# A change to a kernel

A Trainium2 kernel in Tile. Each change is traced through the code before it is run; then its result is given, and at the end why.

## The inputs

From the reference program:

~~~python
D_MODEL = 1024
BATCH = 1
SEQ = 1024
DEPTH = 2
PLE_DIM = 256
HEAD_DIM = 64
DA_HEADS = 4
DA_V = 2 * HEAD_DIM
DA_QK = DA_HEADS * 2 * HEAD_DIM
DA_WIDTH = DA_HEADS * DA_V
MLA_HEADS = 8
MLA_NOPE = 64
MLA_ROPE = 32
MLA_V = 64
MLA_Q_RANK = 256
MLA_KV_RANK = 128
MLA_WIDTH = MLA_HEADS * MLA_V
SW_HEADS = 8
SW_KV_HEADS = 2
SW_GROUP = SW_HEADS // SW_KV_HEADS
SW_WINDOW = 128
SW_WIDTH = SW_HEADS * HEAD_DIM
N_BRANCHES = 3
REL_BUCKETS = 32
REL_MAX_DIST = 128
BIAS_HEADS = DA_HEADS + SW_HEADS
Q_BLOCK = 128
ROPE_THETA = 10000.0
EPS = 1e-6
NEG = -1e30
IN_SIZES = (DA_QK, DA_QK, DA_WIDTH, DA_WIDTH,
            MLA_Q_RANK, MLA_KV_RANK, MLA_ROPE, MLA_WIDTH,
            SW_HEADS * HEAD_DIM, SW_KV_HEADS * HEAD_DIM, SW_KV_HEADS * HEAD_DIM, SW_WIDTH,
            N_BRANCHES * D_MODEL)
IN_TOTAL = sum(IN_SIZES)
kernel_name = "hybrid_diffattn_mla_swa_gated_merge"
_drawn_inputs = setup_inputs
def setup_inputs(seed: int = 0) -> dict:
    key = jax.random.key(seed)
    ks = jax.random.split(key, 24)
    f32 = jnp.float32
    def nrm(k, shape, scale):
        return jax.random.normal(k, shape, f32) * scale
    def gain(k, shape):
        return 1.0 + 0.05 * jax.random.normal(k, shape, f32)
    start = jax.random.randint(ks[2], (BATCH, 1), 0, 4096, dtype=jnp.int32)
    positions = start + jnp.arange(SEQ, dtype=jnp.int32)[None, :]
    return {
        "x": nrm(ks[0], (BATCH, SEQ, D_MODEL), 1.0),
        "p": nrm(ks[1], (DEPTH, BATCH, SEQ, PLE_DIM), 1.0),
        "positions": positions,
        "rel_bias": nrm(ks[3], (REL_BUCKETS, BIAS_HEADS), 0.3),
        "norm_pre": gain(ks[4], (DEPTH, D_MODEL)),
        "norm_post": gain(ks[5], (DEPTH, D_MODEL)),
        "w_in": nrm(ks[6], (DEPTH, D_MODEL, IN_TOTAL), D_MODEL ** -0.5),
        "da_lambda": nrm(ks[7], (DEPTH, 4, HEAD_DIM), 0.1),
        "da_subln": gain(ks[8], (DEPTH, DA_V)),
        "mla_q_norm": gain(ks[9], (DEPTH, MLA_Q_RANK)),
        "mla_w_qb": nrm(ks[10], (DEPTH, MLA_Q_RANK, MLA_HEADS * (MLA_NOPE + MLA_ROPE)), MLA_Q_RANK ** -0.5),
        "mla_kv_norm": gain(ks[11], (DEPTH, MLA_KV_RANK)),
        "mla_w_kvb": nrm(ks[12], (DEPTH, MLA_KV_RANK, MLA_HEADS * (MLA_NOPE + MLA_V)), MLA_KV_RANK ** -0.5),
        "sw_sinks": nrm(ks[13], (DEPTH, SW_HEADS), 0.5),
        "w_br_a": nrm(ks[14], (DEPTH, DA_WIDTH, D_MODEL), DA_WIDTH ** -0.5),
        "w_br_b": nrm(ks[15], (DEPTH, MLA_WIDTH, D_MODEL), MLA_WIDTH ** -0.5),
        "w_br_c": nrm(ks[16], (DEPTH, SW_WIDTH, D_MODEL), SW_WIDTH ** -0.5),
        "w_out": nrm(ks[17], (DEPTH, D_MODEL, D_MODEL), D_MODEL ** -0.5),
        "w_ple_gate": nrm(ks[18], (DEPTH, D_MODEL, D_MODEL), D_MODEL ** -0.5),
        "w_ple_proj": nrm(ks[19], (DEPTH, PLE_DIM, D_MODEL), PLE_DIM ** -0.5),
    }
def setup_inputs(seed=0):
    import zlib
    import numpy as np
    out = dict(_drawn_inputs(seed))
    spreads = {}
    factors = {'mla_q_norm': 6.614, 'mla_kv_norm': 3.902, 'sw_sinks': 8.0}
    for name, (base, spread) in spreads.items():
        noise = np.random.default_rng([zlib.crc32(name.encode()), seed]).standard_normal(out[name].shape)
        drawn = base * np.exp(spread * noise) if base else spread * noise
        out[name] = __import__('jax').numpy.asarray(drawn.astype(out[name].dtype))
    for name, factor in factors.items():
        out[name] = (out[name] * factor).astype(out[name].dtype)
    return out
~~~

## The kernel

This version passes the check below. Parts that the changes do not touch are left out, as marked.

~~~python
import math
from contextlib import ExitStack
import numpy as np
import concourse.bacc as _bacc
import concourse.bass as bass
import concourse.tile as tile
from concourse import mybir
from concourse.bass_utils import run_bass_kernel_spmd
F32 = mybir.dt.float32
F32R = mybir.dt.float32r
I32 = mybir.dt.int32
AF = mybir.ActivationFunctionType
ALU = mybir.AluOpType
AX = mybir.AxisListType
P = 128
S = 1024
D = 1024
DEPTH = 2
KT = D // P
PLE = 256
NEG = -1e30
EPS = 1e-6
FILL = (3, 2, 2, 1, 1, 5, 3)
BANKS = dict(mm=3, av=1, sc=2, tr=2)
OFF = dict(aq=0, ak=512, av=1024, az=1536, bq=2048, bkv=2304, bkr=2432, bz=2464,
           cq=2976, ck=3488, cv=3616, cz=3744, g=4256)
ROPE_INV = (
# ... lines 28 to 31 left out
TWO_PI = (6.283203125, -1.7762184143066406e-05, -5.5631971918046474e-08, -4.298538521657624e-12)
POW20_MOD = (0.3369140625, -8.803496893960983e-05)
PI_BELOW = 3.1415925
MLA_SCALE = 96.0 ** -0.5
def t5_bucket(n):
    if n < 16:
        return n
    return min(16 + int(math.log(n / 16) / math.log(8.0) * 16), 31)
def consts_main():
    c = np.zeros((P, 260), np.float32)
    c[:, 0:128] = np.eye(P, dtype=np.float32)
    q, j = np.arange(P)[:, None], np.arange(P)[None, :]
    c[:, 128:256] = np.where(j > q, np.float32(NEG), np.float32(0.0))
    for p in range(P):
        c[p, 256] = np.float32(ROPE_INV[p % 16])
    return c
class Builder:
    def __init__(self, tc, ctx, io):
        self.tc, self.nc, self.ctx, self.io = tc, tc.nc, ctx, io
        self.n = 0
    def uid(self, s):
        self.n += 1
        return f"{s}_{self.n}"
    def pool(self, name, ctx=None, **kw):
        kw.setdefault("bufs", 1)
        return (ctx or self.ctx).enter_context(self.tc.tile_pool(name=self.uid(name), **kw))
    def copy(self, eng, out, in_, scale=None):
        nc = self.nc
        if eng == "a":
# ... lines 61 to 64 left out
        else:
# ... lines 66 to 68 left out
            else:
                e.tensor_scalar(out, in_, scale, None, ALU.mult)
    def split(self, H, L, src, he="a", le="v", scale=None):
        nc = self.nc
        self.copy(he, H, src, scale)
        h = H.bitcast(F32)
        if scale is None:
            (nc.vector if le == "v" else nc.gpsimd).tensor_tensor(L, src, h, ALU.subtract)
        else:
            nc.vector.scalar_tensor_tensor(L, src, scale, h, ALU.mult, ALU.subtract)
    def keep(self, ins):
        return self.tc.keep_in_program_order(ins)
    def mm(self, ps, terms):
        n = len(terms)
        for i, (w, x) in enumerate(terms):
            self.nc.tensor.matmul(ps, w, x, start=i == 0, stop=i == n - 1)
    def setup(self):
# ... lines 86 to 92 left out
        self.ones = cp.tile([P, P], F32, name="ones")
        nc.vector.memset(self.ones, 1.0)
        self.eps = cp.tile([P, 1], F32, name="eps")
        nc.vector.memset(self.eps, EPS)
        nc.scalar.activation(pe.tile([P, 1], F32, name="root"), self.eps, AF.Sqrt)
        self.x0 = [pe.tile([P, D], F32, tag="x", bufs=8, name=self.uid("x")) for _ in range(8)]
        self.pe = pe
        cm = cp.tile([P, 260], F32, name="cm")
        pre = [cp.tile([P, 8], F32, name=f"pre{l}") for l in range(DEPTH)]
        self.pi = cp.tile([P, P], I32, name="pi")
        self.tb = pe.tile([P, 32, 12], F32, name="tb")
        self.W0 = []
        def load_x(t):
            nc.sync.dma_start(self.x0[t], io["x"][0, t * P:(t + 1) * P, :])
# ... lines 107 to 124 left out
        self.ps = self.pool("psum", space=bass.MemoryType.PSUM)
        self.dr = self.pool("dram", space=bass.MemoryType.DRAM)
        self.xT_d = self.dr.tile([D, S], F32, name="xT_d")
        self.o_d = {(l, b): self.dr.tile([512, S], F32, name=f"o_d{l}{b}")
                    for l in range(DEPTH) for b in "abc"}
        self.g_d = self.dr.tile([3 * D, S], F32, name="g_d")
        self.z_d = {(l, b): self.dr.tile([512, S], F32, name=f"z_d{l}{b}")
                    for l in range(DEPTH) for b in "abc"}
        self.bias_d = self.dr.tile([P, 12 * 384], F32, name="bias_d")
        self.rope_d = self.dr.tile([3, 16, S], F32, name="rope_d")
        self.r_d = {(l, b): self.dr.tile([n, S], F32, name=f"r_d{l}{b}")
                    for l in range(DEPTH) for b, n in (("a", 4), ("b", 8), ("c", 8))}
        self.vecs = [{"pre": pre[l]} for l in range(DEPTH)]
    def setup_vecs(self):
        nc, io, cp = self.nc, self.io, self.cp
        for l in range(DEPTH):
# ... lines 141 to 144 left out
            for nm, src, k in (("subln", io["da_subln"][l], 1), ("qn", io["mla_q_norm"][l], 2),
                               ("kvn", io["mla_kv_norm"][l], 1), ("post", io["norm_post"][l], 8)):
                t = cp.tile([P, k], F32, name=f"{nm}{l}")
# ... lines 148 to 150 left out
    def setup_lambda(self, tp):
        nc, io = self.nc, self.io
        for l in range(DEPTH):
            lm = tp.tile([P, 4, 64], F32, tag="lm", name=f"lm{l}")
# ... lines 155 to 157 left out
            pr = tp.tile([P, 2, 64], F32, tag="pr", name=f"pr{l}")
            lv = lm.rearrange("p (a b) d -> p a b d", b=2)
            nc.gpsimd.tensor_tensor(pr, lv[:, :, 0, :], lv[:, :, 1, :], ALU.mult)
            sm = tp.tile([P, 2], F32, tag="sm", name=f"sm{l}")
# ... lines 162 to 164 left out
            nlam = self.cp.tile([P, 1], F32, name=f"nlam{l}")
# ... lines 166 to 168 left out
            sub = self.cp.tile([P, 1], F32, name=f"sub{l}")
            nc.gpsimd.tensor_scalar(sub, self.vecs[l]["subln"], 1.0 - lam_init, None, ALU.mult)
            self.vecs[l]["sub"] = sub
    def setup_bias(self, tp):
# ... lines 173 to 176 left out
        G = tp.tile([P, 12, 384], F32, name="G")
# ... lines 178 to 186 left out
    def setup_trig(self, tp):
        nc, pi = self.nc, self.pi
        ang, v, k, d1, d0, a1 = (tp.tile([P, P], F32, name=n) for n in
                                 ("ang", "vv", "kk", "d1", "d0", "a1"))
        V = nc.vector
        def rnd(out, in_, step):
            m = 1.5 * 2.0 ** 23 * step
            V.tensor_scalar(out, in_, m, None, ALU.add)
            V.tensor_scalar(out, out, m, None, ALU.subtract)
        def fold(x, dc):
            for d, c in dc:
                V.scalar_tensor_tensor(x, d, -TWO_PI[c], x, ALU.mult, ALU.add)
# ... lines 199 to 218 left out
        tr = tp.tile([P, 3, P], F32, name="trig")
        sn = tp.tile([P, 2, P], F32, name="sincos")
# ... lines 221 to 226 left out
        self.cosT = self.cp.tile([P, 8, 2, 16], F32, name="cosT")
        self.sinT = self.cp.tile([P, 8, 2, 16], F32, name="sinT")
# ... lines 229 to 240 left out
    def load_raw(self, src, pool=None, bufs=2, tag="w"):
        kt, n = src.shape[0] // P, src.shape[1]
        raw = (pool or self.w).tile([P, kt, n], F32, tag=tag + "r", bufs=bufs, name=self.uid("wr"))
        self.nc.sync.dma_start(raw, src.rearrange("(k p) n -> p k n", p=P))
        return raw
    def load_w(self, src, arr=None, le="v", pool=None, bufs=2, tag="w"):
        pool = pool or self.w
        kt, n = src.shape[0] // P, src.shape[1]
        raw = self.W0.pop(0) if self.W0 else self.load_raw(src, pool, bufs, tag)
        if arr is not None:
            return arr(raw)
        H = pool.tile([P, kt, n], F32R, tag=tag + "H", bufs=bufs, name=self.uid("wH"))
        L = pool.tile([P, kt, n], F32R, tag=tag + "L", bufs=bufs, name=self.uid("wL"))
        with self.tc.high_priority():
            self.split(H, L, raw, he="a", le=le)
        return H, L
    def psum(self, tag):
        return self.ps.tile([P, 512], F32, tag=tag, bufs=BANKS[tag],
                            name=self.uid(tag))
    def group(self, ps, kts, stat, mov):
        terms = []
        for kt in range(kts):
            sH, sL = stat(kt)
            mH, mL = mov(kt)
            terms += [(sH, mH), (sH, mL), (sL, mH)]
        n = len(terms)
        for i, (w, x) in enumerate(terms):
            self.nc.tensor.matmul(ps, w, x, start=i == 0, stop=i == n - 1)
            if i % 6 == 5:
                yield
    def unit(self, W, kts, rhs, evac, c0=0, halves=(0, 1), m=P, tag="mm"):
        H, L = W
        for hf in halves:
            ps = self.psum(tag)
            yield from self.group(ps[:m], kts, lambda kt: (H[:, kt, c0:c0 + m], L[:, kt, c0:c0 + m]),
                                  lambda kt: rhs[hf][kt])
            with self.tc.high_priority():
                evac(hf, ps)
            yield
    def big_tiles(self):
        return [[tuple(self.big.tile([P, 512], F32R, tag="big", bufs=32, name=self.uid("big"))
                       for _ in range(2)) for kt in range(KT)] for hf in range(2)]
    def win(self, l, c, n=P):
        return self.io["w_in"][l][:, c:c + n]
    def later(self, *gens, front=False):
        gens = list(gens)
        if front:
            i = 1 if self.fillers and self.fillers[0] is self.started else 0
            self.fillers[i:i] = gens
        else:
            self.fillers += gens
        return gens
    def fill(self, n):
        while n > 0 and self.fillers:
            self.started = self.fillers[0]
            try:
                next(self.fillers[0])
                n -= 1
            except StopIteration:
                self.fillers.pop(0)
    def drain(self, *gens):
        if self.fillers and self.fillers[0] is self.started and self.started not in gens:
            gens = (self.started, *gens)
        for g in gens:
            for _ in g:
                pass
            if g in self.fillers:
                self.fillers.remove(g)
    @staticmethod
    def by_halves(*units):
        for hf in range(2):
            for u in units:
                for _ in range(5):
                    next(u)
        for u in units:
            next(u, None)
    def weave(self, gen, n):
        for _ in gen:
            self.fill(n)
    def sq_add(self, pool, st, src, eng="g"):
        nc = self.nc
        if st is None:
            acc = pool.tile([P, 512], F32, tag="acc", bufs=2, name=self.uid("acc"))
            nc.scalar.activation(acc, src, AF.Square)
            return acc
        sq = pool.tile([P, 512], F32, tag="sq", bufs=2, name=self.uid("sq"))
        nc.scalar.activation(sq, src, AF.Square)
        (nc.gpsimd if eng == "g" else nc.vector).tensor_tensor(st, st, sq, ALU.add)
        return st
    def rstd(self, pool, acc, n):
        nc = self.nc
        ps = self.psum("tr")
        for t in range(4):
            self.nc.tensor.matmul(ps[:, t:t + 1], acc[:, t * P:(t + 1) * P], self.ones[:, 0:1],
                             start=True, stop=True)
        st = pool.tile([P, 4], F32, tag="rs", bufs=2, name=self.uid("rs"))
        nc.scalar.activation(st, ps[:, 0:4], AF.Sqrt, bias=self.eps, scale=1.0 / n)
        nc.vector.reciprocal(st, st)
        dg = pool.tile([P, 4, P], F32, tag="dg", bufs=1, name=self.uid("dg"))
        rs = self.psum("tr")
        for t in range(4):
            nc.vector.tensor_scalar(dg[:, t], self.ident, st[:, t:t + 1], None, ALU.mult)
        for t in range(4):
            self.nc.tensor.matmul(rs[:, t * P:(t + 1) * P], self.ones, dg[:, t], start=True, stop=True)
        return rs
    def norm_split(self, pool, x, w, rs, H, L, he="a", le="v"):
        nc = self.nc
        m = pool.tile([P, 512], F32, tag="m", bufs=2, name=self.uid("m"))
        nc.vector.scalar_tensor_tensor(m, x, w, rs, ALU.mult, ALU.mult)
        self.split(H, L, m, he, le)
    def entry(self):
        nc = self.nc
        w = self.vecs[0]["pre"]
        self.hT = self.big_tiles()
        pl = self.pe
        for hf in range(2):
            xs = self.x0[hf * 4:hf * 4 + 4]
            for x in xs:
                sq = pl.tile([P, D], F32, tag="xsq", bufs=1, name=self.uid("xsq"))
                st = pl.tile([P, 2], F32, tag="xst", bufs=4, name=self.uid("xst"))
                nc.scalar.activation(sq, x, AF.Square, accum_out=st[:, 0:1])
                nc.scalar.activation(st[:, 0:1], st[:, 0:1], AF.Sqrt, bias=self.eps, scale=1.0 / D)
                nc.vector.reciprocal(st[:, 1:2], st[:, 0:1])
                nc.vector.tensor_scalar(x, x, st[:, 1:2], None, ALU.mult)
            for kt in range(KT):
                ps = self.psum("sc" if kt % 2 else "tr")
                for t in range(4):
                    self.nc.tensor.transpose(ps[:, t * P:(t + 1) * P], xs[t][:, kt * P:(kt + 1) * P],
                                        self.ident)
                H, L = self.hT[hf][kt]
                wk = w[:, kt:kt + 1]
                nc.scalar.activation(H, ps, AF.Copy, scale=wk)
                nc.vector.scalar_tensor_tensor(L, ps, wk, H.bitcast(F32), ALU.mult, ALU.subtract)
    def z_unit(self, l, b, j):
        W = self.load_w(self.win(l, OFF[b + "z"] + j * P))
        def evac(hf, ps):
            st = self.zp.tile([P, 512], F32, tag="zs", bufs=2, name=self.uid("zs"))
            self.copy("a", st, ps)
            self.nc.sync.dma_start(
                self.z_d[l, b][j * P:(j + 1) * P, hf * 512:(hf + 1) * 512], st)
        yield from self.unit(W, KT, self.hT, evac)
    def g_unit(self, l, bi, j):
        W = self.load_w(self.win(l, OFF["g"] + bi * D + j * P))
        def evac(hf, ps):
            st = self.zp.tile([P, 512], F32, tag="zs", bufs=2, name=self.uid("zs"))
            self.copy("a", st, ps)
            r0 = bi * D + j * P
            self.nc.sync.dma_start(self.g_d[r0:r0 + P, hf * 512:(hf + 1) * 512], st)
        yield from self.unit(W, KT, self.hT, evac)
    def stack_q(self, pool, l, c, tiles):
        W = self.load_w(self.win(l, c))
        def evac(hf, ps):
            sl = slice(hf * 512, hf * 512 + 512)
            for m in range(2):
                self.split(tiles[m][0:64, sl], tiles[m][64:128, sl], ps[m * 64:m * 64 + 64], scale=0.125)
        yield from self.unit(W, KT, self.hT, evac)
    def stack_k(self, pool, l, c, tiles, swapped):
        W = self.load_w(self.win(l, c))
        def evac(hf, ps):
            sl = slice(hf * 512, hf * 512 + 512)
            for m in range(2):
                self.split(tiles[m][0:64, sl], tiles[m][64:128, sl], ps[m * 64:m * 64 + 64])
                self.nc.sync.dma_start(swapped[m][0:64, sl].bitcast(F32), tiles[m][64:128, sl].bitcast(F32))
                self.nc.sync.dma_start(swapped[m][64:128, sl].bitcast(F32), tiles[m][0:64, sl].bitcast(F32))
        yield from self.unit(W, KT, self.hT, evac)
    def v_unit(self, pool, l, c, put):
        W = self.load_w(self.win(l, c))
        def evac(hf, ps):
            vT = pool.tile([P, 512], F32, tag="vT", bufs=1, name=self.uid("vT"))
            self.copy("a", vT, ps)
            tr = self.psum("tr")
            for t in range(4):
                self.nc.tensor.transpose(tr[:, t * P:(t + 1) * P], vT[:, t * P:(t + 1) * P], self.ident)
            put(hf, tr.rearrange("p (t d) -> p t d", t=4))
        yield from self.unit(W, KT, self.hT, evac)
    def put_rows(self, pool, l, b, R):
        n = R.shape[1]
        tr = self.psum("tr")
        self.nc.tensor.transpose(tr[:n, 0:P], R, self.ident)
        rt = self.zp.tile([n, P], F32, tag="rt", name=self.uid("rt"))
        self.nc.vector.tensor_copy(rt, tr[:n, 0:P])
        self.nc.sync.dma_start(self.r_d[l, b].rearrange("h (i p) -> (h i) p", p=P), rt)
    def wt_tiles(self, pool, bufs=2):
        return tuple(pool.tile([P, 512], F32R, tag=t, bufs=bufs, name=self.uid(t)) for t in ("wtH", "wtL"))
    def diag_tiles(self, pool):
        self.diag = [tuple(pool.tile([P, 512], F32R, name=self.uid("wd")) for _ in range(2))
                     for _ in range(2)]
        for t in self.diag:
            for x in t:
                self.nc.gpsimd.memset(x[:, 0:P].bitcast(F32), 0.0)
    def sw(self, l):
        nc = self.nc
        with ExitStack() as ctx:
            pl = self.pool("sw", ctx)
            sink = pl.tile([P, 8], F32, name=self.uid("sink"))
            nc.gpsimd.dma_start(sink, self.io["sw_sinks"][l:l + 1, :].to_broadcast([P, 8]))
            bias = pl.tile([P, 8, 256], F32, name=self.uid("swb"))
            nc.gpsimd.dma_start(bias, self.bias_ap(4, 8))
            pe = self.pool("swe", ctx, side="right")
            kA = [pe.tile([P, S], F32R, name=self.uid("kA")) for _ in range(2)]
            qs = [pe.tile([P, S], F32R, name=self.uid("q")) for _ in range(2)]
            kB = [pl.tile([P, S], F32R, name=self.uid("kB")) for _ in range(2)]
            qs += [pl.tile([P, S], F32R, name=self.uid("q")) for _ in range(6)]
            Vp = pl.tile([P, 2, 2, 4, P], F32R, name=self.uid("Vp"))
            self.sums = pl.tile([P, 8, 8], F32, name=self.uid("sums"))
            R = pl.tile([P, 8, 8], F32, name=self.uid("R"))
            def put(hf, tr):
                for g in range(2):
                    self.split(Vp[:, g, hf, :, 0:64], Vp[:, g, hf, :, 64:128],
                               tr[:, :, g * 64:(g + 1) * 64])
            self.by_halves(self.stack_k(pl, l, OFF["ck"], kA, kB),
                           self.stack_q(pl, l, OFF["cq"], qs[0:2]))
            self.drain(self.stack_q(pl, l, OFF["cq"] + P, qs[2:4]))
            self.drain(self.v_unit(pl, l, OFF["cv"], put))
            rest = self.later(self.stack_q(pl, l, OFF["cq"] + 2 * P, qs[4:6]),
                              self.stack_q(pl, l, OFF["cq"] + 3 * P, qs[6:8]), front=True)
            late = None
            for g in range(2):
                if g == 1:
                    self.drain(*rest)
                    if not l:
                        self.setup_vecs()
                        self.setup_lambda(pl)
                        self.setup_trig(pl)
                for i in range(8):
                    t = self.sw_tile(l, pl, g, i, bias, sink, qs, kA[g], kB[g], Vp)
                    next(t)
                    self.fill(FILL[0])
                    if late:
                        next(late, None)
                    late = t
            self.fill(FILL[0])
            next(late, None)
            nc.vector.reciprocal(R, self.sums)
            self.put_rows(pl, l, "c", R.rearrange("p h i -> p (h i)"))
            self.fill(FILL[5])
    def sw_tile(self, l, pl, g, i, bias, sink, qs, kA, kB, Vp):
        nc = self.nc
        v = self.vecs[l]
        k0 = 0 if i else P
        w = 256 - k0
        nk = w // P
        pss, mx = [], pl.tile([P, 4], F32, tag="mx", bufs=4, name=self.uid("mx"))
        for c in range(2):
            ps = self.psum("sc").rearrange("p (h k) -> p h k", h=2)
            for hh in range(2):
                q = qs[g * 4 + c * 2 + hh][:, i * P:(i + 1) * P]
                sl = slice((i - 1) * P + k0, (i + 1) * P)
                self.mm(ps[:, hh, k0:], [(q, kA[:, sl]), (q, kB[:, sl])])
            h0 = g * 4 + c * 2
            nc.vector.tensor_tensor(ps[:, :, k0:], ps[:, :, k0:], bias[:, h0:h0 + 2, k0:], ALU.add)
            nc.vector.tensor_reduce(mx[:, 2 * c:2 * c + 2], ps[:, :, k0:], AX.X, ALU.max)
            pss.append(ps)
        sk = sink[:, g * 4:g * 4 + 4]
        st = pl.tile([P, 3, 4], F32, tag="st", bufs=4, name=self.uid("st"))
        nm, sm, es = st[:, 0], st[:, 1], st[:, 2]
        nc.vector.tensor_tensor(mx, mx, sk, ALU.max)
        nc.vector.tensor_scalar(nm, mx, -1.0, None, ALU.mult)
        nc.vector.tensor_tensor(es, sk, mx, ALU.subtract)
        nc.scalar.activation(es, es, AF.Exp)
        e = pl.tile([P, 4, 256], F32, tag="e", bufs=3, name=self.uid("e"))
        for h in range(4):
            nc.scalar.activation(e[:, h, k0:], pss[h // 2][:, h % 2, k0:], AF.Exp,
                                 bias=nm[:, h:h + 1], accum_out=sm[:, h:h + 1])
        nc.vector.tensor_tensor(self.sums[:, g * 4:g * 4 + 4, i], sm, es, ALU.add)
        yield
        terms = []
        for kk in range(nk):
            tr = self.psum("tr")
            for h in range(4):
                self.nc.tensor.transpose(tr[:, h * P:(h + 1) * P], e[:, h, k0 + kk * P:k0 + (kk + 1) * P],
                                    self.ident)
            H, L = self.wt_tiles(pl, 3)
            self.split(H, L, tr)
            t = i - nk + 1 + kk
            vp = Vp[:, g, t // 4, t % 4, :]
            terms += [(vp, H), (vp, L)]
        av = self.psum("sc" if i % 2 else "av")
        self.mm(av, terms)
        o = self.fold_halves(pl, av, 512)
        nc.sync.dma_start(
            self.o_d[l, "c"][g * 256:(g + 1) * 256, i * P:(i + 1) * P].rearrange("(h d) q -> d h q", d=64),
            o.rearrange("p (h q) -> p h q", h=4))
    def fold_halves(self, pl, av, n):
        lo = self.zp.tile([64, n], F32, tag="o", bufs=2, name=self.uid("lo"))
        self.copy("a", lo, av[64:128, :n])
        self.nc.vector.tensor_tensor(lo, av[0:64, :n], lo, ALU.add)
        return lo
    def bias_ap(self, h0, n):
        b = self.bias_d
        return bass.AP(tensor=b.tensor, offset=b.offset + h0 * 384 + 127,
                       ap=[[12 * 384 - 1, P], [384, n], [1, 256]])
    @staticmethod
    def chunks(n):
        if n <= 512:
            return [(0, n)]
        a = max(n - 512, 256)
        return [(0, a), (a, n - a)]
    def rows(self, pl, n, terms, near, sums):
        nc = self.nc
        ch = self.chunks(n)
        st = pl.tile([P, 2], F32, tag="st", bufs=8, name=self.uid("st"))
        pss = []
        for c, (k0, w) in enumerate(ch):
            ps = self.psum("sc")
            self.mm(ps[:, :w], [(q, k[:, k0:k0 + w]) for q, k in terms])
            near(ps, k0, w)
            nc.vector.tensor_reduce(st[:, c:c + 1], ps[:, :w], AX.X, ALU.max, negate=len(ch) == 1)
            pss.append(ps)
        if len(ch) == 2:
            nc.vector.tensor_reduce(st[:, 0:1], st[:, 0:2], AX.X, ALU.max, negate=True)
        e = pl.tile([P, S], F32, tag="e", bufs=4, name=self.uid("e"))
        for c, (k0, w) in enumerate(ch):
            nc.scalar.activation(e[:, k0:k0 + w], pss[c][:, :w], AF.Exp, bias=st[:, 0:1],
                                 accum_out=sums[:, c:c + 1])
        return e
    def weighted(self, pl, ws, b, vterms):
        nc = self.nc
        terms = []
        av = self.av = self.psum("av")
        self.square_sums(av)
        def add(last):
            for i, (w, x) in enumerate(terms):
                self.nc.tensor.matmul(av[:, 0:256], w, x, start=self.first and not i,
                            stop=last and i == len(terms) - 1)
            self.first = self.first and not terms
            terms.clear()
        self.first = True
        for kp in range(b + 1):
            tr = self.psum("tr")
            if kp == b:
                self.diag.reverse()
            H, L = self.diag[0] if kp == b else self.wt_tiles(pl)
            for a in range(2):
                kt = 2 * kp + 1 - a
                for q in range(2):
                    if kt <= 2 * b + q:
                        self.nc.tensor.transpose(tr[:, (2 * a + q) * P:(2 * a + q + 1) * P],
                                       ws[q][:, kt * P:(kt + 1) * P], self.ident)
            z = P if kp == b else 0
            self.split(H[:, z:], L[:, z:], tr[:, z:])
            add(False)
            for a in (1, 0):
                kt = 2 * kp + 1 - a
                terms += vterms(kt, H[:, a * 256:(a + 1) * 256], L[:, a * 256:(a + 1) * 256])
            yield
        add(True)
    def square_sums(self, ps):
        if self.squares:
            sq, ms = self.squares
            for q in range(2):
                self.nc.tensor.matmul(ps[:, 256 + q:257 + q], sq[:, q * P:(q + 1) * P],
                                      self.ones[:, 0:1], start=True, stop=True)
            self.nc.vector.tensor_copy(ms, ps[:, 256:258])
            self.squares = None
    def da(self, l):
        nc = self.nc
        v = self.vecs[l]
        with ExitStack() as ctx:
            pl = self.pool("da", ctx)
            bias = pl.tile([P, 4, 256], F32, name=self.uid("dab"))
            nc.sync.dma_start(bias, self.bias_ap(0, 4))
            heads = []
            self.diag_tiles(pl)
            s0 = pl.tile([P, 4, 8], F32, name=self.uid("s0"))
            ms = pl.tile([P, 4, 8], F32, name=self.uid("ms"))
            self.s0, self.ms = s0, ms
            def prep(h):
                t = {}
                for nm in ("q", "kA", "kB"):
                    t[nm] = [pl.tile([P, S], F32R, tag=f"{nm}{m}", bufs=2, name=self.uid(nm))
                             for m in range(2)]
                for nm in ("VH", "VL"):
                    t[nm] = pl.tile([P, 8, P], F32R, tag=nm, bufs=2, name=self.uid(nm))
                def put(hf, tr):
                    sl = slice(hf * 4, hf * 4 + 4)
                    self.split(t["VH"][:, sl], t["VL"][:, sl], tr)
                heads.append(t)
                return (self.stack_k(pl, l, OFF["ak"] + h * P, t["kA"], t["kB"]),
                        self.stack_q(pl, l, OFF["aq"] + h * P, t["q"]),
                        self.v_unit(pl, l, OFF["av"] + h * P, put))
            for g in prep(0):
                self.weave(g, 1)
            late = iter(())
            for h in range(4):
                nxt = []
                for b in range(4):
                    late = self.da_block(l, pl, h, b, heads[h], bias, late)
                    if not b and h < 3:
                        nxt = self.later(*prep(h + 1), front=True)
                self.drain(*nxt)
            self.weave(late, FILL[1])
            self.square_sums(self.psum("av"))
            f = lambda t: t.rearrange("p h i -> p (h i)")
            s0, ms = f(s0), f(ms)
            nc.vector.reciprocal(s0, s0)
            nc.vector.tensor_tensor(ms, ms, s0, ALU.mult)
            nc.vector.tensor_tensor(ms, ms, s0, ALU.mult)
            nc.scalar.activation(ms, ms, AF.Sqrt, bias=self.eps, scale=1.0 / P)
            nc.vector.reciprocal(ms, ms)
            nc.vector.tensor_tensor(ms, ms, s0, ALU.mult)
            self.put_rows(pl, l, "a", ms)
            self.fill(FILL[6])
    def da_block(self, l, pl, h, b, t, bias, late):
        nc = self.nc
        nlam = self.vecs[l]["nlam"]
        ws = []
        for i in (2 * b, 2 * b + 1):
            n = (i + 1) * P
            es = []
            def near(ps, k0, w):
                a = max(n - 256, k0)
                if a < k0 + w:
                    nc.vector.tensor_tensor(ps[:, a - k0:w], ps[:, a - k0:w],
                                            bias[:, h, a - n + 256:k0 + w - n + 256], ALU.add)
            sm = pl.tile([P, 6], F32, tag="sm", bufs=4, name=self.uid("sm"))
            for m in range(2):
                q = t["q"][m][:, i * P:(i + 1) * P]
                es.append(self.rows(pl, n, [(q, t["kA"][m]), (q, t["kB"][m])], near,
                                    sm[:, 2 * m:2 * m + 2]))
                if not m:
                    next(late, None)
                    self.fill(FILL[2])
            e0, e1 = es
            s0 = self.s0[:, h, i:i + 1]
            if n > 512:
                nc.vector.tensor_tensor(s0, sm[:, 0:1], sm[:, 1:2], ALU.add)
                nc.vector.tensor_tensor(sm[:, 2:3], sm[:, 2:3], sm[:, 3:4], ALU.add)
            else:
                nc.gpsimd.tensor_copy(s0, sm[:, 0:1])
            nc.vector.reciprocal(sm[:, 4:5], sm[:, 2:3])
            nc.vector.scalar_tensor_tensor(sm[:, 5:6], sm[:, 4:5], nlam, s0, ALU.mult, ALU.mult)
            nc.vector.scalar_tensor_tensor(
                e0[:, :n], e1[:, :n], sm[:, 5:6], e0[:, :n], ALU.mult, ALU.add)
            ws.append(e0)
            next(late, None)
            self.fill(FILL[1])
        self.weave(late, FILL[2])
        def vterms(kt, H, L):
            return [(t["VH"][:, kt], H), (t["VH"][:, kt], L), (t["VL"][:, kt], H)]
        def rest():
            yield from self.weighted(pl, ws, b, vterms)
            o = self.zp.tile([P, 256], F32, tag="o", bufs=2, name=self.uid("o"))
            av = self.av
            self.copy("a", o, av[:, :256])
            sq = pl.tile([P, 256], F32, tag="sq", bufs=2, name=self.uid("sq"))
            nc.scalar.activation(sq, av[:, :256], AF.Square)
            self.squares = sq, self.ms[:, h, 2 * b:2 * b + 2]
            nc.sync.dma_start(self.o_d[l, "a"][h * P:(h + 1) * P, b * 256:(b + 1) * 256], o)
        return rest()
    def mla(self, l):
        nc, io = self.nc, self.io
        v = self.vecs[l]
        with ExitStack() as ctx:
            pl = self.pool("mla", ctx)
            kH = [pl.tile([P, S], F32R, name=self.uid("kH")) for _ in range(2)]
            kL = [pl.tile([P, S], F32R, name=self.uid("kL")) for _ in range(2)]
            cq = [[tuple(pl.tile([P, 512], F32R, name=self.uid("cq")) for _ in range(2))
                   for _ in range(2)] for _ in range(2)]
            ckv = [[tuple(pl.tile([P, 512], F32R, name=self.uid("ckv")) for _ in range(2))]
                   for _ in range(2)]
            tq = pl.tile([P, S], F32, name=self.uid("tq"))
            nc.gpsimd.memset(tq[0:64], MLA_SCALE)
            for c, r0 in ((2, 64), (2, 80), (0, 96), (1, 112)):
                nc.sync.dma_start(tq[r0:r0 + 16], self.rope_d[c])
            pq = pl
            with ExitStack() as c2:
                self.mla_entry(l, self.pool("mlan", c2), kH, kL, cq, ckv)
            pl = self.pool("mlah", ctx)
            self.diag_tiles(pl)
            heads = {}
            sums = pl.tile([P, 8, 8, 2], F32, name=self.uid("sums"))
            nc.gpsimd.memset(sums, 0.0)
            self.sums = sums
            def prep(h):
                def arr(raw):
                    H = self.w.tile([P, 2, P], F32R, tag="wH", bufs=2, name=self.uid("wH"))
                    L = self.w.tile([P, 2, P], F32R, tag="wL", bufs=2, name=self.uid("wL"))
                    with self.tc.high_priority():
                        for d0, s0, n in ((0, 0, 96), (96, 80, 16), (112, 64, 16)):
                            self.split(H[:, :, d0:d0 + n], L[:, :, d0:d0 + n], raw[:, :, s0:s0 + n])
                    return H, L
                W = self.load_w(io["mla_w_qb"][l][:, h * 96:(h + 1) * 96], arr)
                qH, qL = (pq.tile([P, S], F32R, tag=t, bufs=2, name=self.uid(t)) for t in ("qH", "qL"))
                def evac_q(hf, ps):
                    sl = slice(hf * 512, hf * 512 + 512)
                    m = pq.tile([P, 512], F32, tag="m", bufs=1, name=self.uid("m"))
                    nc.vector.tensor_tensor(m, ps, tq[:, sl], ALU.mult)
                    self.split(qH[:, sl], qL[:, sl], m)
                yield from self.unit(W, 2, cq, evac_q)
                heads.setdefault(h, {})["q"] = qH, qL
            def prep_kv(h):
                u = h % 2
                vp = pl.tile([P, 8, P], F32R, tag="vp", bufs=2, name=self.uid("vp"))
                def evac_kv(hf, ps):
                    sl = slice(hf * 512, hf * 512 + 512)
                    vT = pl.tile([P, 512], F32, tag="vT", name=self.uid("vT"))
                    self.copy("a", vT, ps)
                    self.split(kH[u][0:64, sl], kL[u][0:64, sl], vT[0:64], le="g")
                    tr = self.psum("tr")
                    for t in range(4):
                        self.nc.tensor.transpose(tr[:, t * 64:(t + 1) * 64], vT[64:128, t * P:(t + 1) * P],
                                            self.ident[64:128, 64:128])
                    t4 = slice(hf * 4, hf * 4 + 4)
                    self.split(vp[:, t4, 0:64], vp[:, t4, 64:128],
                               tr[:, 0:256].rearrange("p (t d) -> p t d", t=4))
                W = self.load_w(io["mla_w_kvb"][l][:, h * P:(h + 1) * P])
                yield from self.unit(W, 1, ckv, evac_kv)
                heads.setdefault(h, {}).update(k=(kH[u], kL[u]), vp=vp)
            self.weave(prep(0), 2)
            self.weave(prep_kv(0), 2)
            late = iter(())
            for h in range(8):
                nxt = []
                for b in range(4):
                    late = self.mla_block(l, pl, h, b, late=late, **heads[h])
                    if b == 1 and h < 7:
                        nxt += self.later(prep(h + 1), front=True)
                    if b == 2 and h < 7:
                        nxt += self.later(prep_kv(h + 1), front=True)
                self.drain(*nxt)
            self.weave(late, FILL[3])
            R = pl.tile([P, 8, 8], F32, name=self.uid("R"))
            nc.vector.tensor_tensor(R, sums[:, :, :, 0], sums[:, :, :, 1], ALU.add)
            nc.vector.reciprocal(R, R)
            self.put_rows(pl, l, "b", R.rearrange("p h i -> p (h i)"))
    def mla_entry(self, l, p2, kH, kL, cq, ckv):
        nc = self.nc
        v = self.vecs[l]
        N = 416
        WH = p2.tile([P, KT, N], F32R, name=self.uid("WH"))
        WL = p2.tile([P, KT, N], F32R, name=self.uid("WL"))
        for c in range(4):
            sl = slice(2 * c, 2 * c + 2)
            raw = self.w.tile([P, 2, N], F32, tag="wr", bufs=2, name=self.uid("wr"))
# ... lines 776 to 779 left out
        for hf in range(2):
            raws = []
            st = p2.tile([P, 2, 4], F32, tag="st", bufs=2, name=self.uid("st"))
            for t in range(4):
# ... lines 784 to 788 left out
                r = p2.tile([P, 512], F32, tag="raw", bufs=5, name=self.uid("raw"))
                nc.vector.tensor_copy(r[:, :N], ps[:, :N])
                sq = p2.tile([P, 256], F32, tag="sq", bufs=2, name=self.uid("sq"))
# ... lines 792 to 795 left out
                rot = p2.tile([P, 2, 32], F32, tag="rot", bufs=2, name=self.uid("rot"))
# ... lines 797 to 810 left out
            for j in range(4):
# ... lines 812 to 814 left out
                if j < 3:
                    H, L = cq[hf][j] if j < 2 else ckv[hf][0]
# ... lines 817 to 819 left out
                else:
                    sl = slice(hf * 512, hf * 512 + 512)
                    for u in range(2):
                        self.split(kH[u][64:128, sl], kL[u][64:128, sl], tr[64:128])
    def mla_block(self, l, pl, h, b, q, k, vp, late):
        nc = self.nc
        ws = []
        for i in (2 * b, 2 * b + 1):
            n = (i + 1) * P
            def near(ps, k0, w):
                if k0 + w == n:
                    nc.vector.tensor_tensor(ps[:, w - P:w], ps[:, w - P:w], self.cmask, ALU.add)
# ... lines 832 to 837 left out
        def vterms(kt, H, L):
            return [(vp[:, kt], H), (vp[:, kt], L)]
        def rest():
            yield from self.weighted(pl, ws, b, vterms)
            o = self.fold_halves(pl, self.av, 256)
            nc.sync.dma_start(self.o_d[l, "b"][h * 64:(h + 1) * 64, b * 256:(b + 1) * 256], o)
        return rest()
    def merge(self, l):
        nc, io = self.nc, self.io
        v = self.vecs[l]
        with ExitStack() as ctx:
            pl = self.pool("merge", ctx)
            y = [[pl.tile([P, 512], F32, name=self.uid("y")) for _ in range(KT)] for _ in range(2)]
            while self.fillers:
                self.drain(self.fillers[0])
            for bi, b in enumerate("abc"):
                if b == "b":
                    og = [[tuple(self.big.tile([P, 512], F32R, tag="big", bufs=32, name=self.uid("og"))
                                 for _ in range(2)) for _ in range(4)] for _ in range(2)]
                else:
                    og = [[tuple(pl.tile([P, 512], F32R, tag=t, bufs=8, name=self.uid(t))
# ... lines 859 to 864 left out
                for j in range(KT):
                    if j % 2 == 0:
                        W = self.load_w(io["w_br_" + b][l][:, j * P:(j + 2) * P])
                    r0 = bi * D + j * P
                    s = pl.tile([P, S], F32, tag="sig", bufs=4, name=self.uid("sig"))
                    nc.sync.dma_start(s, self.g_d[r0:r0 + P, :])
                    nc.scalar.activation(s, s, AF.Sigmoid)
                    def evac(hf, ps):
                        yy, sh = y[hf][j], s[:, hf * 512:(hf + 1) * 512]
                        if b == "a":
                            nc.vector.tensor_tensor(yy, ps, sh, ALU.mult)
                            return
                        nc.vector.tensor_tensor(sh, ps, sh, ALU.mult)
                        if b == "b":
                            nc.gpsimd.tensor_tensor(yy, sh, yy, ALU.add)
                        else:
                            nc.vector.tensor_tensor(yy, sh, yy, ALU.add)
                            self.split(*self.yT[hf][j], yy)
# ... lines 883 to 885 left out
    def gated(self, l, pl, b, hf, j, out):
        nc = self.nc
        src = (slice(j * P, (j + 1) * P), slice(hf * 512, (hf + 1) * 512))
        o = pl.tile([P, 512], F32, tag="o", bufs=3, name=self.uid("o"))
        z = pl.tile([P, 512], F32, tag="z", bufs=3, name=self.uid("z"))
        nc.sync.dma_start(o, self.o_d[l, b][src])
        nc.sync.dma_start(z, self.z_d[l, b][src])
        rb = pl.tile([P, 512], F32, tag="rb", bufs=3, name=self.uid("rb"))
# ... lines 894 to 898 left out
        sg = pl.tile([P, 512], F32, tag="sg", bufs=3, name=self.uid("sg"))
# ... lines 900 to 907 left out
    def tail(self, l):
        nc, io = self.nc, self.io
        v = self.vecs[l]
        with ExitStack() as ctx:
            pl = self.pool("tail", ctx)
            pT = [[tuple(pl.tile([P, 512], F32R, name=self.uid("pT")) for _ in range(2))
                   for _ in range(2)] for _ in range(2)]
            def load_p(hf):
                pt = pl.tile([P, 4, PLE], F32, tag="pt", name=self.uid("pt"))
                nc.sync.dma_start(
                    pt, io["p"][l, 0, hf * 512:(hf + 1) * 512, :].rearrange("(t p) d -> p t d", p=P))
                for kt in range(2):
                    tr = self.psum("tr")
                    for t in range(4):
                        self.nc.tensor.transpose(tr[:, t * P:(t + 1) * P], pt[:, t, kt * P:(kt + 1) * P],
                                            self.ident)
                    self.split(*pT[hf][kt], tr)
            xn = [[pl.tile([P, 512], F32, name=self.uid("xn")) for _ in range(KT)] for _ in range(2)]
# ... lines 926 to 928 left out
            for hf in range(2):
                acc, xs = None, []
                if not l:
                    for t in range(4):
                        x = px.tile([P, D], F32, tag="x", bufs=4, name=self.uid("x"))
# ... lines 934 to 936 left out
                for j in range(KT):
                    W = self.load_w(io["w_out"][l][:, j * P:(j + 1) * P], le="v")
                    def evac(h_, ps):
                        nonlocal acc
                        nc.vector.tensor_copy(xn[hf][j], ps)
                        acc = self.sq_add(pl, acc, ps, "v" if j == KT - 1 else "g")
# ... lines 943 to 946 left out
                for j in range(KT):
                    x = xn[hf][j]
                    if l:
                        xo = px.tile([P, 512], F32, tag="xo", bufs=3, name=self.uid("xo"))
# ... lines 951 to 965 left out
            def put_out(hf, j):
                for t in range(4):
                    tr = self.psum("tr")
                    for kk in range(4):
                        self.nc.tensor.transpose(tr[:, kk * P:(kk + 1) * P],
                                       xn[hf][j + kk][:, t * P:(t + 1) * P], self.ident)
                    ot = pl.tile([P, 512], F32, tag="ot", bufs=4, name=self.uid("ot"))
                    self.copy("av"[t % 2], ot, tr)
                    r0 = hf * 512 + t * P
                    nc.sync.dma_start(io["out"][r0:r0 + P, j * P:(j + 4) * P], ot)
                    yield
            for hf in range(2):
                acc = None
                for j in range(KT):
                    if j % 4 == 0:
                        Wp = self.load_w(io["w_ple_proj"][l][:, j * P:(j + 4) * P], pool=pl, tag="p", bufs=1)
                    W = self.load_w(io["w_ple_gate"][l][:, j * P:(j + 1) * P], le="v")
                    x = xn[hf][j]
                    sg = pl.tile([P, 512], F32, tag="sg", bufs=2, name=self.uid("sg"))
                    def evac_p(h_, ps):
                        self.pp = ps
                    def evac_g(h_, ps):
                        nc.scalar.activation(sg, ps, AF.Sigmoid)
# ... lines 989 to 1025 left out
def program(tc, **io):
    with ExitStack() as ctx:
        Builder(tc, ctx, io).build()
NAMES = ("x", "p", "positions", "rel_bias", "norm_pre", "norm_post", "w_in", "da_lambda", "da_subln",
         "mla_q_norm", "mla_w_qb", "mla_kv_norm", "mla_w_kvb", "sw_sinks", "w_br_a", "w_br_b", "w_br_c",
         "w_out", "w_ple_gate", "w_ple_proj")
def kernel(**inputs):
    arrays = {n: np.ascontiguousarray(np.asarray(inputs[n])) for n in NAMES}
    arrays["cm"] = consts_main()
    nc = _bacc.Bacc("TRN2", target_bir_lowering=False, num_devices=1)
    io = {n: nc.dram_tensor(n, a.shape, mybir.dt.from_np(a.dtype), kind="ExternalInput").ap()
          for n, a in arrays.items()}
    io["out"] = nc.dram_tensor("out_0_dram", (S, D), F32, kind="ExternalOutput").ap()
    with tile.TileContext(nc) as tc:
        program(tc, **io)
    r = run_bass_kernel_spmd(nc, [arrays], core_ids=[0])
    return r.results[0]["out_0_dram"].reshape(1, S, D)
~~~

## The check

Each version is built for the chip and then run in the instruction-level simulator with its race detector on. The run must end, and the outputs must be finite and agree with the reference within bounds. A version can fail by a data race, a semaphore race, a deadlock, NaN or inf, wrong values, a read of memory that it has not written, or a refusal by the build. The simulator fills memory that was never written with NaN and refuses most reads of bytes that still belong to an earlier tile. Tile gives a tile its slot at its first write; tiles of one tag take their slots in the order in which the code first writes them, while other ready work may be reordered; a deadlock over slots is found when the kernel is built. The race detector takes semaphore waits and drains, with what follows from them, as order. Queue order serves between TensorE's matmuls and transposes, except in the row-tile case below; on another engine it does not order a compute instruction's write after an earlier compute instruction's read, whatever the distance. It also counts as data races, when nothing orders them, two engines on one PSUM bank and 32-partition quadrant, reads included; two matmuls from different row tiles of one tiling mode into one bank and quadrant; and two Pool instructions in which different Q7 cores both read or both write the same 16 partitions, the cores being counted from each operand's start partition. A wait on an engine's compute instruction covers its earlier compute instructions. Most reads of SBUF or PSUM bytes last written under another tensor's name are refused, padding included.

## Change 1, to the kernel above

~~~diff
--- before.py
+++ after.py
@@ -403,6 +403,23 @@
                 self.nc.sync.dma_start(swapped[m][0:64, sl].bitcast(F32), tiles[m][64:128, sl].bitcast(F32))
                 self.nc.sync.dma_start(swapped[m][64:128, sl].bitcast(F32), tiles[m][0:64, sl].bitcast(F32))
         yield from self.unit(W, KT, self.hT, evac)
+    def rows_q(self, pool, l, c, tiles):
+        W = self.load_w(self.win(l, c))
+        def evac(hf, ps):
+            sl = slice(hf * 512, hf * 512 + 512)
+            for m in range(2):
+                a, b = slice(m * 64, m * 64 + 64), slice(64 - m * 64, 128 - m * 64)
+                self.split(tiles[m][a, sl], tiles[m][b, sl], ps[a], scale=0.125)
+        yield from self.unit(W, KT, self.hT, evac)
+    def rows_k(self, pool, l, c, tiles, low):
+        W = self.load_w(self.win(l, c))
+        def evac(hf, ps):
+            sl = slice(hf * 512, hf * 512 + 512)
+            for m in range(2):
+                a, b = slice(m * 64, m * 64 + 64), slice(64 - m * 64, 128 - m * 64)
+                self.split(tiles[m][a, sl], low[a, sl], ps[a])
+                self.nc.sync.dma_start(tiles[m][b, sl].bitcast(F32), tiles[m][a, sl].bitcast(F32))
+        yield from self.unit(W, KT, self.hT, evac)
     def v_unit(self, pool, l, c, put):
         W = self.load_w(self.win(l, c))
         def evac(hf, ps):
@@ -554,6 +571,42 @@
             nc.scalar.activation(e[:, k0:k0 + w], pss[c][:, :w], AF.Exp, bias=st[:, 0:1],
                                  accum_out=sums[:, c:c + 1])
         return e
+    def two(self, pss, qs, ks, low, at=(0, 1)):
+        nc = self.nc
+        for ps, q, k in zip(pss, qs, ks):
+            nc.tensor.matmul(ps, q, k, start=True, stop=False)
+        for ps, q, m in zip(pss, qs, at):
+            a = slice(m * 64, m * 64 + 64)
+            nc.tensor.matmul(ps, q[a], low[a], start=False, stop=True)
+    def two_rows(self, pl, n, qs, kA, kL, near, sums):
+        nc = self.nc
+        ch = [(0, n)]
+        if n > 512:
+            b = max(n - 512, 256)
+            ch = [(0, n - b), (n - b, b)]
+        w = ch[0][1]
+        pss = [[self.psum("sc")] for _ in range(2)]
+        sts = [pl.tile([P, 2], F32, tag="st", bufs=8, name=self.uid("st")) for _ in range(2)]
+        self.two([p[0][:, :w] for p in pss], qs, [x[:, :w] for x in kA], kL[:, :w])
+        for m in range(2):
+            near(pss[m][0], 0, w)
+            nc.vector.tensor_reduce(sts[m][:, 0:1], pss[m][0][:, :w], AX.X, ALU.max, negate=len(ch) == 1)
+        for m in range(2):
+            st = sts[m]
+            if len(ch) == 2:
+                k0, w1 = ch[1]
+                ps = self.psum("sc")
+                a = slice(m * 64, m * 64 + 64)
+                self.mm(ps[:, :w1], [(qs[m], kA[m][:, k0:n]), (qs[m][a], kL[a, k0:n])])
+                near(ps, k0, w1)
+                nc.vector.tensor_reduce(st[:, 1:2], ps[:, :w1], AX.X, ALU.max)
+                nc.vector.tensor_reduce(st[:, 0:1], st[:, 0:2], AX.X, ALU.max, negate=True)
+                pss[m].append(ps)
+            e = pl.tile([P, S], F32, tag="e", bufs=4, name=self.uid("e"))
+            for c, (k0, w) in enumerate(ch):
+                nc.scalar.activation(e[:, k0:k0 + w], pss[m][c][:, :w], AF.Exp, bias=st[:, 0:1],
+                                     accum_out=sums[m][:, c:c + 1])
+            yield e
     def weighted(self, pl, ws, b, vterms):
         nc = self.nc
         terms = []
@@ -607,17 +660,18 @@
             self.s0, self.ms = s0, ms
             def prep(h):
                 t = {}
-                for nm in ("q", "kA", "kB"):
+                for nm in ("q", "kA"):
                     t[nm] = [pl.tile([P, S], F32R, tag=f"{nm}{m}", bufs=2, name=self.uid(nm))
                              for m in range(2)]
+                t["kL"] = pl.tile([P, S], F32R, tag="kL", bufs=2, name=self.uid("kL"))
                 for nm in ("VH", "VL"):
                     t[nm] = pl.tile([P, 8, P], F32R, tag=nm, bufs=2, name=self.uid(nm))
                 def put(hf, tr):
                     sl = slice(hf * 4, hf * 4 + 4)
                     self.split(t["VH"][:, sl], t["VL"][:, sl], tr)
                 heads.append(t)
-                return (self.stack_k(pl, l, OFF["ak"] + h * P, t["kA"], t["kB"]),
-                        self.stack_q(pl, l, OFF["aq"] + h * P, t["q"]),
+                return (self.rows_k(pl, l, OFF["ak"] + h * P, t["kA"], t["kL"]),
+                        self.rows_q(pl, l, OFF["aq"] + h * P, t["q"]),
                         self.v_unit(pl, l, OFF["av"] + h * P, put))
             for g in prep(0):
                 self.weave(g, 1)
@@ -654,13 +708,12 @@
                     nc.vector.tensor_tensor(ps[:, a - k0:w], ps[:, a - k0:w],
                                             bias[:, h, a - n + 256:k0 + w - n + 256], ALU.add)
             sm = pl.tile([P, 6], F32, tag="sm", bufs=4, name=self.uid("sm"))
-            for m in range(2):
-                q = t["q"][m][:, i * P:(i + 1) * P]
-                es.append(self.rows(pl, n, [(q, t["kA"][m]), (q, t["kB"][m])], near,
-                                    sm[:, 2 * m:2 * m + 2]))
-                if not m:
-                    next(late, None)
-                    self.fill(FILL[2])
+            two = self.two_rows(pl, n, [x[:, i * P:(i + 1) * P] for x in t["q"]], t["kA"], t["kL"],
+                                near, [sm[:, 0:2], sm[:, 2:4]])
+            es.append(next(two))
+            next(late, None)
+            self.fill(FILL[2])
+            es.append(next(two))
             e0, e1 = es
             s0 = self.s0[:, h, i:i + 1]
             if n > 512:
~~~

### Trace

1. Hunks, in order.
 - `rows_q`: writes `tiles[m]` `[P, S]` with H at partitions `a` and L at `b`. For m=0, a=0:64 and b=64:128; for m=1, the reverse.
 - `rows_k`: writes H to `tiles[m][a]`, L to the shared `low[a]`, and copies H to `tiles[m][b]` by one DMA.
 - `two`: four matmuls over two PSUM tiles, the last two on 64 rows.
 - `two_rows`: replaces `rows` in `da`. It touches tag `sc` (PSUM), tag `st` (8), tag `e` (4), and splits at 512 columns.
 - `prep`: drops `kB` (2 tags × 2 bufs) and adds `kL` (1 tag × 2 bufs).
 - `da_block`: makes the generator, takes `next(two)` twice, with `late` and `fill` between them.

2. Operand layout of `rows_q`. For m=1, `self.split(tiles[1][64:128, sl], tiles[1][0:64, sl], ps[64:128], scale=0.125)`. H is written at partitions 64:128. The `scalar_tensor_tensor` then reads `src` = `ps[64:128]` and `h` = H at 64:128, and writes L at 0:64. The inputs share a quadrant start and only one of them is in PSUM; the output goes to SBUF. For m=0 it is the former `stack_q` form. Is every byte of q written before `two` reads it? Both halves of the partitions are covered for hf 0 and 1, so all 1024 columns are.

3. `rows_k`. For m=0: H at `kA[0][0:64]`, L at `kL[0:64]`, DMA of H to `kA[0][64:128]`. For m=1: H at `kA[1][64:128]`, L at `kL[64:128]`, DMA to `kA[1][0:64]`. `kL` is filled on all 128 partitions by the two trips, and under its own name. The DMA source and destination are disjoint partition ranges of one tile, so its reads and writes do not overlap. The in-tile order ACT write → DMA read is a tracked dependency.

4. Algebra. The full matmul gives (qH + qL)·kH because q stacks H and L while kA holds kH twice. The second matmul gives `q[a]`·`low[a]` with `q[a]` = qH, hence qH·kL. The sum is qH·kH + qL·kH + qH·kL. The old form also had qL·kL, since `kB` was kA swapped; that term is the product of two residuals, of second order. No wrong value from this step.

5. Is the 64-row matmul legal, and safe against the full one? `q[64:128]` and `low[64:128]` both start at partition 64, a legal row position. In `two`, ps0 gets the full array and then rows 0:64, ps1 gets the full array and then rows 64:128. The two row-tiled matmuls (rows 0 and rows 64) write different tiles, and live PSUM tiles never share a bank. The check's bank rule concerns different row tiles of one tiling mode, and within each bank there is only one 64-row tile. `start=False` adds onto columns whose bits the full matmul set, over the same `[:, :w]`. Whether queue order covers the full → row-64 pair in one bank is not stated by the Trainium skill in exact terms; this stays a small doubt, and a dynamic one.

6. Chunk arithmetic, since w and k0 feed `near`. n=128..512: one chunk. n=640: b=max(128,256)=256, ch=[(0,384),(384,256)]. n=768: [(0,512),(512,256)]. n=896: b=384, [(0,512),(512,384)]. n=1024: [(0,512),(512,512)]. All widths are at most 512 fp32, one bank. `near` for n=640, chunk 0: a=max(384,0)=384, and 384 < 384 is false, so it is skipped; chunk 1: a=384, bias columns 0:256. For n=896, chunk 1: a=640, ps columns 128:384, bias 0:256. These agree with the old `chunks` results for the same n.

7. Slots of `sc` for a short row, n=128 (h=0, b=0, i=0). `BANKS = dict(mm=3, av=1, sc=2, tr=2)`, so `sc` has two slots, and the four tags together fill the 8 banks. `pss = [[self.psum("sc")] for _ in range(2)]` names A and B. The first matmuls of `two` take slot 0 (A) and slot 1 (B). Reduces follow with `negate=True`. Then for m=0 the exp reads A and yields; for m=1 the exp reads B. The next row's A' waits for the exp on A and B' for the exp on B. Neither exp waits for a later `sc` tile. `late` and `fill` between the two `next(two)` calls use `av`, `tr` and `mm` in the printed paths, so nothing there asks for `sc` while B is held. n up to 512 (i=0..3) closes.

8. Slots for n=640 (b=2, i=4). A and B are again written by `two`, so both slots are held. The question is who frees A before a third tile is written. Sequence for m=0:
 - `near(pss[0][0])` and the reduce on A into `sts[0][:, 0:1]`, now without negate as `len(ch) == 1` is false.
 - `near` and the reduce on B into `sts[1][:, 0:1]`.
 - `ps = self.psum("sc")`, call it C; its first write is `self.mm(ps[:, :w1], ...)`.
 - reduce on C into `st[:, 1:2]`, then `tensor_reduce(st[:, 0:1], st[:, 0:2], ..., negate=True)`.
 - `nc.scalar.activation(e[:, k0:k0 + w], pss[m][c][:, :w], AF.Exp, bias=st[:, 0:1], ...)` for c=0 reads A, for c=1 reads C.

9. Follow the waits. C's matmul needs a free `sc` slot. A's slot is released only after A's last accessor, the exp with c=0. That exp needs `st[:, 0:1]` from the combined reduce, which needs `st[:, 1:2]`, which needs the reduce over C, which needs C's matmul. That is a cycle through A. The other slot holds B, whose last accessor is the exp of m=1. It comes after D, that row's own second tile, and D is of the same tag, so it is first written after C in code order. So B cannot be freed either.

10. Could reordering help? Slots of one tag are taken in the order of first writes: A, B, C, D. Other ready work can move ahead, but it does not remove the data dependence of exp(A) on C. Could C be given a slot before B? No: B's matmul is the second instruction of `two`, written before C. The old `rows` finished one m entirely, with at most two `sc` tiles live (`pss` of 2 chunks), so it fitted in two slots exactly. The new form needs three live at once with two slots.

11. Remaining places. SBUF: four `[P, S]` tiles of `kB` (16 KiB per partition) are replaced by two of `kL` (8 KiB), so space falls. `st` has 8 slots with two per row. `e` has 4 slots, as before, with two per row and two rows live per block. `sums[m][:, c:c+1]` writes `sm[:, 0:2]` and `sm[:, 2:4]`, the same columns as before, and `sm[:, 1:2]` is read only for n > 512, when it is written. The hidden bodies (`copy`, `setup` and others) do not alter the `sc` count, which is printed in `BANKS` and used in `psum`.

12. Weighing. The row-tile doubt of step 5 could only show once the kernel runs. The slot cycle of steps 8 and 9 is certain on every schedule from the first row with n=640, and it is found while the kernel is built. No operand seen would be refused earlier. The forecast is a deadlock over the two `sc` PSUM slots.

Verdict before the run: it deadlocks (chance of passing: 2 in 100).

### Result

The version deadlocked.

~~~text
DeadlockException: Deadlock detected!
Tile sc_477_2638 (needed by I-2639, InstMatmult from kernel.py::84) is waiting for a slot of tag 'sc' of pool 'psum_15' (bufs=2); all of that tag's slots are held by sc_473_2628, sc_474_2629.
Tile vT_537_2991 (needed by I-2992, InstTensorCopy from kernel.py::62) is waiting for a slot of tag 'vT' of pool 'da_370' (bufs=1); all of that tag's slots are held by vT_534_2957.
Tile kA_574_3163 (needed by I-3271, InstTensorCopy from kernel.py::62) is waiting for a slot of tag 'kA0' of pool 'da_370' (bufs=2); all of that tag's slots are held by kA_380_2022, kA_444_2506.
Tile mm_629_3404 (needed by I-3405, InstMatmult from kernel.py::268) is waiting for a slot of tag 'mm' of pool 'psum_15' (bufs=3); all of that tag's slots are held by mm_536_2966, mm_594_3225, mm_602_3277.
Tile wH_681_3699 (needed by I-3701, InstTensorCopy from kernel.py::62) is waiting for a slot of tag 'wH' of pool 'w_3' (bufs=2); all of that tag's slots are held by wH_627_3400, wH_662_3597.
Tile wr_757_4067 (needed by I-4068, InstDMACopy from kernel.py::244) is waiting for a slot of tag 'wr' of pool 'w_3' (bufs=2); all of that tag's slots are held by wr_680_3697, wr_722_3888.
If the tiles on a line above must be live at the same time, raise bufs= for their tag or give some of them another tag.
  line 1092, in kernel: with tile.TileContext(nc) as tc:
~~~

## Trying a fix

Steps 8 to 10 found it: sc_473_2628 and sc_474_2629 are A and B, and sc_477_2638, first written by `mm` at line 84, is C. With bufs=2 the third live tile needs a slot from another tag; `tr` has two and no suspended generator holds one.

~~~diff
--- before.py
+++ after.py
@@ -596,5 +596,5 @@
             if len(ch) == 2:
                 k0, w1 = ch[1]
-                ps = self.psum("sc")
+                ps = self.psum("tr")
                 a = slice(m * 64, m * 64 + 64)
                 self.mm(ps[:, :w1], [(qs[m], kA[m][:, k0:n]), (qs[m][a], kL[a, k0:n])])
~~~

A and B keep both `sc` slots, while C and later D each take one `tr` slot and are read by their exp before any further `tr` tile is named in that generator. The bank total stays 8. Rows with n > 512 follow blocks whose transposes finish within three `next(late)` calls, so the four `e` slots suffice. The remaining risk is the untested pair of a full matmul and a 64-row one in one bank, which the deadlock hid. Chance of passing: 77 in 100.

The patched version passed the check.

The build ended and the check passed, so moving C and D to `tr` cures the cycle and keeps the paired matmuls and the shared `kL`. The patched version was not run on a chip. It gives up part of `tr`: second chunks now share its two slots with the transposes of `weighted` and `v_unit`. The full and 64-row matmuls in one bank raised no objection, and no printed place needs the same mending.

## Why change 1 failed

The rule is the check's own: Tile gives a tile its slot at its first write, tiles of one tag are first written in code order, and a deadlock over slots is found when the kernel is built.

Before the change `rows` finished one m, exps included, before the next began. A row of two chunks had two `sc` tiles live, as many as `BANKS` gives. After it, A and B of both m are written first and hold both slots; the exp that is A's last reader needs the maximum over C, and C cannot be written until A or B is released.

On a chip. The build stops while the instructions are being ordered, so no program exists and nothing reaches a chip.

The trace in hindsight. The forecast was right. Steps 8 and 9 decided it, with step 10 ruling out reordering.

Step 6 is false where it says the chunks "agree with the old `chunks` results for the same n". The old code gives [(0,256),(256,384)] for 640, [(0,256),(256,512)] for 768 and [(0,384),(384,512)] for 896. The new code gives [(0,384),(384,256)], [(0,512),(512,256)] and [(0,512),(512,384)]. Of the four lengths in step 6, only 1024 agrees. The bias still lands on the last 256 columns, so this does no harm.

The doubt in step 5, a full matmul followed by a 64-row one in the same bank, also stands in the patched version. The simulator accepted it there, which by itself settles nothing about the chip. The PSUM page of the Trainium skill says that matmuls start and complete in program order, and the collision that it measured between TensorE writes is between different row tiles of one tiling mode.

To carry over. When a change interleaves work that used to run one part after the other, go to each first write of a tile and count the tiles of its tag that are then live, the new one included. If there are more than the tag's bufs, and the last reader of every tile that holds a slot depends on the new tile or on a later tile of the tag, the build deadlocks. Check every size of the work, since the short rows here fit and only the rows of two chunks do not.
